# A change to a kernel

A Trainium2 kernel in raw Bass. Each change is traced through the code before it is run; then its result is given, and at the end why.

## The inputs

From the reference program:

~~~python
D_MODEL = 1024
BATCH = 1
SEQ = 512
DEPTH = 2
N_MIXERS = 2
N_HGRN_LAYERS = (DEPTH + 1) // 2
N_DSA_LAYERS = DEPTH // 2
HGRN_EXPAND = 128
HGRN_HEADS = D_MODEL // HGRN_EXPAND
HGRN_DK = HGRN_EXPAND
HGRN_DV = D_MODEL // HGRN_HEADS
HGRN_CHUNK = 32
ATT_HEADS = 16
ATT_HEAD_DIM = D_MODEL // ATT_HEADS
ATT_KV_HEADS = 2
ATT_GROUP = ATT_HEADS // ATT_KV_HEADS
IDX_HEADS = 8
IDX_HEAD_DIM = 64
TOPK_MAX = 256
Q_BLOCK = 128
DSA_SPLITS = (ATT_HEADS * ATT_HEAD_DIM, ATT_KV_HEADS * ATT_HEAD_DIM, ATT_KV_HEADS * ATT_HEAD_DIM,
              IDX_HEADS * IDX_HEAD_DIM, IDX_HEAD_DIM, IDX_HEADS)
DSA_IN_WIDTH = sum(DSA_SPLITS)
REL_BUCKETS = 32
REL_MAX_DIST = 128
D_FF = 2816
CONV_WIDTH = 3
EPS = 1e-6
NEG_BIG = -1e30
TINY = 1e-30
N_MIXERS_2 = 3
GRID_W = 64
N_HEADS = 16
HEAD_DIM = D_MODEL // N_HEADS
N_KV_HEADS = 4
ROPE_THETA = 10000.0
HY_ORDER = 2
HY_EMB_DIM = 33
HY_FILTER_WIDTH = 64
HY_FAST_DECAY = 0.3
HY_SLOW_DECAY = 1.5
HY_TARGET = 1e-2
S5_GROUP = 16
def setup_inputs(seed=0):
    out = dict(first_inputs(seed))
    for name, value in second_inputs(seed + 1).items():
        if name != "x":
            out[name + "_2"] = value
    return out
def setup_inputs(seed=0):
    import zlib
    import numpy as np
    out = dict(_drawn_inputs(seed))
    spreads = {}
    factors = {'rel_bias': 4.501,
     'ffn_conv_b': 3.834,
     'norm1_g_2': 4.652,
     'norm2_g_2': 6.547,
     'final_g_2': 2.957,
     'attn_q_gain_2': 8.0,
     'attn_k_gain_2': 8.0,
     'hy_conv_b_2': 4.749,
     'hy_f_b1_2': 4.105,
     'hy_f_b2_2': 3.017,
     'hy_f_freq_2': 8.0,
     'ffn_conv_b_2': 8.0}
    for name, (base, spread) in spreads.items():
        noise = np.random.default_rng([zlib.crc32(name.encode()), seed]).standard_normal(out[name].shape)
        drawn = base * np.exp(spread * noise) if base else spread * noise
        out[name] = __import__('jax').numpy.asarray(drawn.astype(out[name].dtype))
    for name, factor in factors.items():
        out[name] = (out[name] * factor).astype(out[name].dtype)
    return out
~~~

## The kernel

This version passes the check below. Parts that the changes do not touch are left out, as marked.

~~~python
import math
from contextlib import ExitStack
import numpy as np
import concourse.bass as bass
from concourse import mybir
F = mybir.dt.float32
R = mybir.dt.float32r
ALU = mybir.AluOpType
ACTF = mybir.ActivationFunctionType
AX_X = mybir.AxisListType.X
MUL, ADD, SUB = ALU.mult, ALU.add, ALU.subtract
L = 512
D = 1024
NT = D // 128
# ... lines 15 to 17 left out
EPS = 1e-6
# ... lines 19 to 24 left out
GROUPS = ((0, 4), (4, 8), (8, 11))
ACT_RING = 10
NE, NADA = 4, 7
STAT, OTHER, OB, HB = 7, 3, 3, 7
OBANK = 5
LEVEL_BANKS = (2, 4, 5, 6)
ORDER = [0, 1, 2, 3, None, 4, 5, 6, 7, 8]
LAG = 2
FFN_R = (2, 6, 11, 15)
# ... lines 34 to 40 stand in the diff
def second_bank(r, j):
    return 6 if j == 6 else 3 if NEXT[r][0].startswith("ffn") else 1
def logit_bank(u, e):
# ... lines 44 to 53 left out
ADA = {0: (0, 0, 6), 1: (0, 6, 6), 2: (1, 0, 12)}
# ... lines 55 to 62 left out
    at = 0
# ... lines 64 to 124 left out
    def then_inc(self, sem, by):
        return self
# ... lines 127 to 131 left out
    def wait_ge(self, sem, value):
        if self.e is not None and self.seen.get(sem, 0) < value:
            self.seen[sem] = value
            self.e.wait_ge(sem, value)
    @property
    def matmul(self):
        return self.e.matmul if self.e else nothing
# ... lines 139 to 142 left out
    def activation(self):
        return self.e.activation if self.e else nothing
# ... lines 145 to 151 left out
    def tensor_tensor(self):
        return self.e.tensor_tensor if self.e else nothing
    @property
    def tensor_scalar(self):
        return self.e.tensor_scalar if self.e else nothing
    @property
    def scalar_tensor_tensor(self):
        return self.e.scalar_tensor_tensor if self.e else nothing
# ... lines 160 to 166 left out
    def reciprocal(self):
        return self.e.reciprocal if self.e else nothing
# ... lines 169 to 187 left out
    def mark(self, name, *events, by=1):
        self.total[name] = self.total.get(name, 0) + by
        for event in events:
            self.value[event] = (name, self.total[name])
        self.newest[name.split("_")[0]] = (name, self.total[name])
        return (self.handles[name] if self.handles else None), by
    def end(self, engine, stage):
        self.value["end", stage, engine] = self.newest[engine]
    def at(self, *event):
        if self.counted is None:
            return None, 0
        name, value = self.counted[event]
        return self.handles[name], value
# ... lines 201 to 206 left out
        placed, at = [], 0
# ... lines 208 to 271 left out
def build(nc, A, out):
    ctx = ExitStack()
    with ctx:
        names = [0]
        def sb(shape, dt=F, stack=ctx):
            names[0] += 1
            return stack.enter_context(nc.sbuf_tensor(f"sb{names[0]}", list(shape), dt))
        banks8 = ctx.enter_context(nc.psum_tensor("ps", [128, 8, 512], F))
        ps = [banks8[:, b, :] for b in range(8)]
        FB = (4, 5, 6, 7)
        factor, factor_2 = banks8[:, 4:8, 0:128], banks8[:, 4:8, 128:256]
# ... lines 283 to 290 left out
        ident, ones = sb([128, 128]), sb([128, 128])
        quad = sb([128, 4, L])
        sq, ht = ([quad[:, 2 * i + n, :] for n in range(2)] for i in range(2))
        rb = [sb([128, L]) for _ in range(2)]
        eps, warm = sb([128, 1]), sb([128, 1])
# ... lines 296 to 301 left out
        g1c = sb([128, 8])
        lbt = sb([128, 4, 8])
        scratch = nc.dram_tensor("bias_by_distance", (16, 128, 640), F, kind="Internal")
# ... lines 305 to 307 left out
        with ExitStack() as st:
            H = Memory()
# ... lines 310 to 323 left out
        with ExitStack() as st:
            S = Memory()
# ... lines 326 to 367 left out
        def v(name, i=0, n=1):
            a, m = VEC[name]
            assert i + n <= m
            return vec[:, a + i:a + i + n]
# ... lines 372 to 387 left out
        Y.first = [t.rearrange("p (t c) -> p t c", t=4) for t in (Y.A4b[:, :], acc4[:, :], whf[fw["i"] % NW][:, 0:1024])]
# ... lines 389 to 400 left out
        def conv_weights(n):
            if n in (0, 1):
                wt = lambda tap, tile: v("cw0", 132 * n + 44 * tap + tile)
                bias = lambda tile: v("cb0", 44 * n + tile)
# ... lines 405 to 416 left out
        def alternate(t, n, first, second, step=1):
# ... lines 418 to 427 left out
        mark, at = signals.mark, signals.at
        def pe_program(pe):
            mark, at, end = signals.mark, signals.at, signals.end
            freed = [None] * 8
            def wait_bank(b):
                for event in freed[b] or ():
                    pe.wait_ge(*at(*event))
# ... lines 435 to 447 left out
            def project(sem, key, banks, done, then, tile=None, ready=None, rows=None, cols=(0, 1)):
                it = items[key]
                a, b = w_views(it)
                tile = tile or (lambda k: (hh[:, k, :], hl[:, k, :]))
                rows = rows or range(it["kt"])
                wait_weights(key)
                if rows[0] == 0:
                    for j in cols:
                        wait_bank(banks[j])
                for k in rows:
                    for event in ready(k):
                        pe.wait_ge(*at(*event))
                    for j in cols:
                        bk = banks[j]
                        c = slice(128 * j, 128 * j + 128)
                        last = k == it["kt"] - 1
                        m = product(ps[bk][:, :], [((a[:, k, c], b[:, k, c]), tile(k))], k == 0, last)
                        if last:
                            m.then_inc(*mark(sem, done[j], *([("used", key)] if j == 1 else [])))
                            freed[bk] = then[j]
            def project_half(key, j, half, bank, rows, ready, tile=None):
                it, hs = items[key], HALVES[half]
# ... lines 470 to 479 left out
            def project_tokens(key, c0, n, o, tt, ready):
                a, b = w_views(items[key])
                wait_weights(key)
                c = slice(128 * tt, 128 * tt + 128)
                for k in range(NT):
                    for event in ready(k):
# ... lines 486 to 494 stand in the diff
                pe.wait_ge(*at("inverse", *name))
                for tt in of:
                    p = slice(32 * tt, 32 * tt + 32)
                    wait_bank(FB[tt])
                    m = pe.matmul(ps[FB[tt]][:, to:to + 128], ones[p, :], rb[i][p, 0:128], start=True, stop=True, skip_group_check=True)
                m.then_inc(*mark("pe_stat", ("spread", *name)))
            def normalise(stage, i):
                spread(0, i, (stage,))
                for b in FB:
# ... lines 504 to 517 stand in the diff
                for j in range(2):
                    b = banks[1][j]
                    wait_bank(b)
                    project_half(key, j, 0, b, range(kt), ready, tile).then_inc(*mark(sem, ("res", r, 6 + j, 0)))
                    freed[b] = [("x", r, 6 + j, 0)]
# ... lines 523 to 536 left out
            def token_sums(squares, first, last, of):
                for tt in of:
                    m = pe.matmul(ps[STAT][:, tt:tt + 1], squares[:, 128 * tt:128 * tt + 128], ones[:, 0:1], start=first and tt == 0, stop=last,
                                  skip_group_check=True)
# ... lines 541 to 591 left out
            def halved_start(sem, r, keys, banks, done, then):
                stage, i = NEXT[r]
                ready = lambda half, k: [("h", stage, half, k, "hi"), ("h", stage, half, k, "lo")]
                for k in range(NT):
                    for n in range(2):
                        for j in range(2):
                            if k == 0:
                                wait_bank(banks[n][j])
                            project_half(keys[n], j, 0, banks[n][j], (k,), lambda k: ready(0, k))
                    if k == 2:
                        squared_half(r, 1)
                    elif k == 5:
                        spread_half(stage, i, 1)
                for n in range(2):
                    for k in range(NT):
                        for j in range(2):
                            m = project_half(keys[n], j, 1, banks[n][j], (k,), lambda k: ready(1, k))
# ... lines 609 to 623 stand in the diff
                        late()
                    names = [("res", r, 2 * n + i) for i in range(2)]
                    then = [[("x", r, 2 * n + i)] for i in range(2)]
                    if amid and n == 0:
                        rows, between = amid
                        project(sem, keys[n], banks[n % 2], names, then, tile=tile, ready=ready, rows=range(rows))
                        between()
                        project(sem, keys[n], banks[n % 2], names, then, tile=tile, ready=ready, rows=range(rows, NT))
                    elif n < len(begun):
                        project(sem, keys[n], banks[n % 2], names, then, tile=tile, ready=ready, rows=range(begun[n], NT))
# ... lines 634 to 637 left out
                    elif stats and n == 3:
                        project(sem, keys[n], banks[n % 2], names, then, tile=tile, ready=ready, cols=(0,))
                        squared(4)
                        squared(5)
                        project(sem, keys[n], banks[n % 2], names, then, tile=tile, ready=ready, cols=(1,))
# ... lines 643 to 807 left out
                    residual(sem, r0 + gi, [(stage, "down", gi, j) for j in range(4)], ((0, 1), (4, 5)),
                             lambda k: [("a", n, t0 + k, "hi"), ("a", n, t0 + k, "lo")],
                             tile=lambda k: (N.ah[:, (t0 + k) % ACT_RING, :], N.al[:, (t0 + k) % ACT_RING, :]),
                             stats=last, gain=n == 1, late=ada_last if last and n in ADA else None)
# ... lines 812 to 834 left out
            def attend(stage, logits, value, M, begun=0):
# ... lines 836 to 838 left out
                def turn(u):
                    keys = units[u][2]
                    for e in range(2):
                        b = turn_bank(u, e)
                        pe.wait_ge(*at("scaled", stage, u, e))
                        wait_bank(b)
                        for s in range(keys // 128):
                            c = slice(128 * s, 128 * s + 128)
                            m = pe.transpose(ps[b][:, c], M.P[2 * (u % 4) + e][:, c], ident[:, :])
                        m.then_inc(*mark(sem, ("turned", stage, u, e)))
                        freed[b] = [("pt", stage, u, e)]
                def values_of(u):
# ... lines 851 to 859 left out
                    for s in range(keys // 128):
                        for e in range(2):
                            m = pe.matmul(ps[OBANK][64 * e:64 * e + 64, q], value(j, s), M.PT[e][:, s, q], start=s == 0, stop=s == keys // 128 - 1,
                                          skip_group_check=True)
                    m.then_inc(*mark(sem, ("valued", stage, u), *([("value", stage, j)] if tt == 3 else [])))
                def values(j):
# ... lines 866 to 873 left out
                    for s in range(4):
                        q0 = 128 * s if stage == "dsa" else 0
                        for e in range(2):
                            m = pe.matmul(ps[OBANK][64 * e:64 * e + 64, q0:L], value(j, s), M.PT[e][:, s, q0:L], start=s == 0, stop=s == 3,
                                          skip_group_check=True)
# ... lines 879 to 894 left out
            def dsa():
# ... lines 896 to 951 left out
                    return m
                pe.wait_ge(*at("dv"))
# ... lines 954 to 965 stand in the diff
                def rotate_middle(n):
                    b1, b2 = ((4, 5), (6, 7))[n % 2]
# ... lines 968 to 970 left out
                    pe.wait_ge(*at("rot_sq", n))
# ... lines 972 to 977 left out
                    else:
                        pe.wait_ge(*at("pairs"))
                        for tt in range(4):
                            m = pe.matmul(ps[b1][:, 2 * tt:2 * tt + 2], sq[n % 2][:, 128 * tt:128 * tt + 128], T.pairs[:, :], start=True, stop=True,
                                          skip_group_check=True)
                    m.then_inc(*mark("pe_attn", ("rot_sum", n)))
# ... lines 984 to 986 left out
                    pe.matmul(ps[b2][:, :], T.perm[:, :], T.qg[n % 2][:, :], start=True, stop=True).then_inc(*mark("pe_attn", ("rot_perm", n)))
                    freed[b2] = [("rot_sin", n)]
                def rotate_end(n):
                    pe.wait_ge(*at("inverse", "rot", n))
# ... lines 991 to 997 left out
                    m.then_inc(*mark("pe_stat", ("spread", "rot", n)))
                def turn(new):
                    for n in waiting["end"]:
                        if n < 4:
                            rotate_end(n)
# ... lines 1003 to 1012 stand in the diff
                    if c0 == 0:
                        wait_bank(b)
                    m = project_tokens(("attn", "v"), 0, 256, ps[b][:, c0:c0 + 256], tt, ready)
                    if c0:
                        m.then_inc(*mark("pe_attn", ("av_mm", half), *([("used", ("attn", "v"))] if half else [])))
# ... lines 1018 to 1148 left out
            end("pe", "begin")
            normalise("hgrn", 0)
            hgrn()
# ... lines 1152 to 1158 stand in the diff
            ffn(3)
        def act_program(act):
            mark, at, end = signals.mark, signals.at, signals.end
# ... lines 1162 to 1175 left out
            def ahead(key):
                split(items[key]["i"] + NW)
            def rms(dst, bank, n, done, name):
                act.wait_ge(*at(*done))
                act.activation(dst, ps[bank][:, 0:dst.shape[1]], ACTF.Sqrt, bias=eps[:, 0:1], scale=1024.0 / n).then_inc(
                    *mark("act_stat", ("rms", *name)))
            def shifted(stage, shift, then=None):
                for j in range(NT):
                    t = ht[j % 2]
                    if shift is None:
                        act.wait_ge(*at("t", stage, j))
                        m = act.activation(hh[:, j, :], t[:, :], ACTF.Copy)
                    else:
                        act.wait_ge(*at("t", stage, j))
                        m = act.activation(hh[:, j, :], t[:, :], ACTF.Identity, bias=mod[:, shift + j:shift + j + 1])
                    m.then_inc(*mark("act_h", ("h", stage, j, "hi")))
                if then:
                    ahead(then)
# ... lines 1194 to 1199 stand in the diff
            def normalise(r, then, shift=None):
                stage, i = NEXT[r]
                rms_half(r, 0)
                squares_half(r, 6, 1)
                for half, hs in enumerate(HALVES):
                    for j in range(NT):
                        t, o = ht[j % 2][:, hs], hh[:, j, hs]
                        act.wait_ge(*at("t", stage, half, j))
                        if shift is None:
                            m = act.activation(o, t, ACTF.Copy)
                        else:
                            m = act.activation(o, t, ACTF.Identity, bias=mod[:, shift + j:shift + j + 1])
                        m.then_inc(*mark("act_h", ("h", stage, half, j, "hi"), *([("h", stage, j, "hi")] if half else [])))
                        if half == 0 and j == 1:
                            squares_half(r, 7, 1)
                        elif half == 0 and j == 4:
                            rms_half(r, 1)
                ahead(then)
# ... lines 1218 to 1225 stand in the diff
                for i in ((0, 1) if gain else (0,)):
                    g = v("final_norm", j) if i else 1.0
                    act.wait_ge(*at("x", r, j))
                    dst = (ht if i else sq)[1 if j in (0, 5, 7) else 0]
                    if j >= 6:
                        act.wait_ge(*at("sq_used", r, i, j - 2))
                    elif j == 5:
                        act.wait_ge(*at("sq_used", r, i, None))
                    elif j >= 2:
                        act.wait_ge(*at("acc", r, i, j - 1))
                    act.activation(dst[:, :], x[:, j, :], ACTF.Square, scale=g).then_inc(*mark("act_sq", ("sq", r, i, j)))
# ... lines 1237 to 1279 left out
            def hgrn():
# ... lines 1281 to 1315 left out
                def head_diagonal(h):
# ... lines 1317 to 1320 left out
                    for tt in range(4):
                        act.activation(rb[1][:, 128 * tt:128 * tt + 128], rb[0][:, 128 * (h % 2):128 * (h % 2) + 128], ACTF.Copy,
                                       scale=block_of[:, tt:tt + 1]).then_inc(*mark("act_stat", ("diagonal", h)))
# ... lines 1324 to 1327 left out
                def collect(h, n):
                    act.wait_ge(*at("scores", h, n))
                    if n < 7:
                        act.wait_ge(*at("collect", h, None))
                        bl = 1 << n
                        o, src = (t.rearrange("p (t q) -> p t q", t=4) for t in (H.S[h % 2][:, :], ps[level_bank(h, n)]))
# ... lines 1334 to 1465 left out
            def dsa(before):
                fence(before)
                def load_bias(j):
                    for h in (2 * j, 2 * j + 1):
                        src = bass.AP(tensor=scratch, offset=128 * 640 * h + 127, ap=[[639, 128], [1, 512]])
# ... lines 1471 to 1505 left out
                for c in range(4):
                    for i in range(2):
                        j, b = 2 * c + i, ((0, 1) if c % 2 else (2, 3))[i]
                        act.wait_ge(*at("dq_mm", j))
                        act.activation(S.q[:, j, :], ps[b][:, :], ACTF.Copy, scale=0.125).then_inc(*mark("act_dsa", ("dq", j)))
                    if c < 3:
                        ahead(("dsa", "q", c))
                def soften(u, e):
# ... lines 1514 to 1518 left out
                    act.activation(P, P, ACTF.Exp, bias=S.nm[:, c:c + 1], scale=1.0, accum_out=S.sm[:, c:c + 1]).then_inc(
                        *mark("act_dsa", ("exp", "dsa", u, e)))
                attend("dsa", S, soften)
# ... lines 1522 to 1533 stand in the diff
                def rotate(n, b, gain):
                    i = n % 2
                    act.wait_ge(*at("rot_mm", n))
                    if n >= 2:
                        act.wait_ge(*at("rot_t", n - 2))
                    act.activation(T.qg[i][:, :], ps[b][:, :], ACTF.Copy, scale=gain).then_inc(*mark("act_attn", ("rot_g", n)))
                    if n >= 2:
                        act.wait_ge(*at("rot_sum", n - 2))
                    act.activation(sq[i][:, :], ps[b][:, :], ACTF.Square).then_inc(*mark("act_attn", ("rot_sq", n)))
                def turn(new, banks, gain):
                    for n in waiting:
                        rms(rb[n % 2][:, 0:256] if n < 4 else T.rq[:, 8 * n - 32:8 * n - 24], ((4, 5), (6, 7))[n % 2][0], 64, ("rot_sum", n), ("rot", n))
                    waiting[:] = new
                    for i, n in enumerate(new):
                        rotate(n, banks[i], gain)
# ... lines 1549 to 1570 left out
            def hyena(before):
# ... lines 1572 to 1588 left out
                def tokens(i):
                    for half in range(2):
# ... lines 1591 to 1595 left out
                        src = ps[token_bank(i, half)][:, :].rearrange("p (t c) -> p t c", t=2)
# ... lines 1597 to 1657 left out
            normalise(1, ("hgrn", "out", 3))
            ffn(0, "hgrn")
            normalise(4, ("ffn0", "down", len(GROUPS) - 1, 3))
# ... lines 1661 to 1667 stand in the diff
            normalise(13, ("ffn2", "down", len(GROUPS) - 1, 3), 48)
            hyena("ffn2")
            normalise(14, ("hy", "out", 3), 72)
            ffn(3, "hy")
        def dve_program(dve):
# ... lines 1673 to 1676 left out
            def step(*name):
                return mark("dve_step", name)
# ... lines 1679 to 1685 left out
            def ahead(key):
                after = items[key]["i"] + NW
                if after < len(by_number) and not by_number[after]["special"]:
                    split_low(after)
# ... lines 1690 to 1692 left out
            def inverse(t, name):
                dve.wait_ge(*at("rms", *name))
                dve.reciprocal(t, t).then_inc(*mark("dve_stat", ("inverse", *name)))
            def blocks(t):
                return t.rearrange("p (t q) -> p t q", t=4)
            def shifted(stage, r, gain, shift, then=None, within=None):
                dve.wait_ge(*at("spread", stage))
                for j in range(NT + 1):
                    if j < NT:
                        dve.wait_ge(*at("x", r, j))
                        if j >= 2:
                            dve.wait_ge(*at("h", stage, j - 2, "lo"))
                        dve.scalar_tensor_tensor(blocks(ht[j % 2]), blocks(x[:, j, :]), gain(j), factor, MUL, MUL).then_inc(*mark("dve_h", ("t", stage, j)))
                    if j:
                        k = j - 1
                        dve.wait_ge(*at("h", stage, k, "hi"))
                        t, high = ht[k % 2], hh[:, k, :].bitcast(F)
                        if shift is None:
                            m = dve.tensor_tensor(hl[:, k, :], t[:, :], high, SUB)
                        else:
                            m = dve.scalar_tensor_tensor(hl[:, k, :], t[:, :], mod[:, shift + k:shift + k + 1], high, ADD, SUB)
                        m.then_inc(*mark("dve_h", ("h", stage, k, "lo")))
                        if k == 1 and within:
                            within()
                if then:
                    ahead(then)
            def normalise(stage, i, r, gain, shift=None, then=None, within=None):
                inverse(rb[i][:, 0:128], (stage,))
                shifted(stage, r, gain, shift, then, within)
            ended = {}
            def added(r, j, half):
                banks, scale = ended[r]
                hs, b = HALVES[half], banks[1 - half][j - 6] if r == LAST or half == 0 else second_bank(r, j)
                dve.wait_ge(*at("res", r, j, half))
                dve.wait_ge(*at("x", r - 1, j))
                if scale is None:
                    m = dve.tensor_tensor(x[:, j, hs], x[:, j, hs], ps[b][:, hs], ADD)
                else:
                    m = dve.scalar_tensor_tensor(x[:, j, hs], ps[b][:, hs], mod[:, scale + j:scale + j + 1], x[:, j, hs], MUL, ADD)
# ... lines 1732 to 1743 stand in the diff
                            if j >= 2:
                                dve.wait_ge(*at("h", stage, half, j - 2, "lo"))
                            dve.scalar_tensor_tensor(pieces(ht[j % 2][:, hs]), pieces(x[:, j, hs]), gain(j), own, MUL, MUL).then_inc(
                                *mark("dve_h", ("t", stage, half, j)))
                        if j:
# ... lines 1749 to 1751 left out
                            if shift is None:
                                m = dve.tensor_tensor(hl[:, k, hs], t, high, SUB)
                            else:
                                m = dve.scalar_tensor_tensor(hl[:, k, hs], t, mod[:, shift + k:shift + k + 1], high, ADD, SUB)
# ... lines 1756 to 1764 stand in the diff
                dve.tensor_scalar(g1c[:, :], mod[:, base + 8:base + 16], 1.0, None, ADD).then_inc(*step("g1", stage, 0))
                dve.wait_ge(*at("g1", stage, 0))
                dve.tensor_tensor(g1c[:, :], g1c[:, :], v(gain, 8 * layer, 8), MUL).then_inc(*step("g1", stage, 1))
                dve.wait_ge(*at("g1", stage, 1))
                normalise_halves(r, lambda j: g1c[:, j:j + 1], base, then)
            def accumulate(r, j, gain):
                for i in ((0, 1) if gain else (0,)):
                    one, total = ht if i else sq
                    dve.wait_ge(*at("sq", r, i, j))
                    if j > 1:
                        dve.wait_ge(*at("acc", r, i, j - 1))
                    dve.tensor_tensor(total[:, :], total[:, :], one[:, :], ADD).then_inc(*mark("dve_acc", ("acc", r, i, j)))
            def gained(j, hs, name):
                dve.wait_ge(*at("x", *((LAST, j) if len(name) == 2 else (LAST, *name[1:]))))
                dve.tensor_scalar(xg[:, j, hs], x[:, j, hs], v("final2", j), 32.0, MUL, MUL).then_inc(*mark("dve_x", name))
# ... lines 1780 to 1830 left out
                    dve.tensor_copy(x[:, j, :], ps[j % 4][:, :]).then_inc(*mark("dve_x", ("x", 0, j)))
# ... lines 1832 to 1923 left out
            def ffn(n, before):
# ... lines 1925 to 1927 left out
                scale = None if n < 2 else scale_of(stage)
                fence(before)
                def conv(cv, tile, b, dst, name):
                    dve.wait_ge(*at(name + "_0", n, tile))
                    found = taps(dst, ps[b], offset)
                    for k, (tap, o, i) in enumerate(found):
                        last = k == len(found) - 1
# ... lines 1935 to 1938 left out
                def ada_end(b):
                    layer, b0, blocks = ADA[n]
# ... lines 1941 to 1967 left out
                for gi, (p0, p1) in enumerate(GROUPS):
                    for p in range(p0, p1):
# ... lines 1970 to 1994 left out
                        if gi and p == p0:
                            residual(r0 + gi - 1, ((0, 1), (4, 5)), [(stage, "down", gi - 1, j) for j in range(4)], scale, stats=False)
                            ada(slot)
                            slot += 1
# ... lines 1999 to 2004 stand in the diff
                n, sem = len(units), f"dve_{stage}"
                def finish(j):
                    low(hl[:, j, :], ps[OBANK][:, :], hh[:, j, :], "dve_h", ("h", f"{stage}_o", j))
                for i in range(n + ALAG + 1):
# ... lines 2009 to 2011 left out
                    if 0 <= u < n:
# ... lines 2013 to 2015 left out
                        dve.reciprocal(M.rs[:, c], M.sm[:, c]).then_inc(*mark(sem, ("rs", stage, u)))
# ... lines 2017 to 2030 left out
            def dsa(before):
# ... lines 2032 to 2039 left out
                for tt in range(1, 4):
                    keys, o = 128 * (tt + 1), S.sel[tt]
                    for h in range(8):
                        dve.wait_ge(*at("relu", n))
                        src = S.relu[n % 2][:, 0:keys]
# ... lines 2045 to 2054 left out
                for tt in range(1, 4):
# ... lines 2056 to 2059 left out
                    for k in range(TOPK // 8):
                        dve.wait_ge(*at("left", tt, k))
                        dve.max(S.m8[:, :], o).then_inc(*step("eight", tt, k))
                        dve.wait_ge(*at("eight", tt, k))
                        dve.match_replace(o, S.m8[:, :], o, GONE).then_inc(*step("left", tt, k + 1))
                    dve.wait_ge(*at("left", tt, TOPK // 8))
                    dve.tensor_scalar(S.masked[tt], o, GONE, NEG, ALU.is_gt, MUL).then_inc(*mark("dve_dsa", ("sel", tt)))
                def soften(u):
# ... lines 2068 to 2070 left out
                    for e in range(2):
                        dve.wait_ge(*at("T", 2 * j + e))
                        dve.tensor_tensor_reduce(S.P[c + e][:, 0:keys], ps[logit_bank(u, e)][:, 0:keys],
                                                 S.T[(2 * j + e) % 4][:, 384 - 128 * tt:512], 1.0, -3e38, ADD, ALU.max, S.mx[:, c + e:c + e + 1]).then_inc(
                            *mark("dve_dsa", ("logits_read", "dsa", u, e)))
                    dve.wait_ge(*at("logits_read", "dsa", u, 1))
                    dve.tensor_scalar(S.nm[:, c:c + 2], S.mx[:, c:c + 2], -1.0, None, MUL).then_inc(*mark("dve_dsa", ("max", "dsa", u)))
# ... lines 2078 to 2106 stand in the diff
                def rotate_middle(n):
                    i = n % 2
                    b2 = ((4, 5), (6, 7))[i][1]
                    if n < 4:
                        inverse(rb[i][:, 0:256], ("rot", n))
                    else:
                        r, nr = (t[:, 8 * n - 32:8 * n - 24] for t in (T.rq, T.nrq))
                        inverse(r, ("rot", n))
                        dve.wait_ge(*at("inverse", "rot", n))
                        dve.tensor_scalar(nr, r, -4.0, None, MUL).then_inc(*step("minus", n))
# ... lines 2117 to 2131 left out
                def rotate_end(n):
# ... lines 2133 to 2136 left out
                    two = lambda t: t.rearrange("p (a q) -> p a q", a=2)
                    dve.tensor_tensor(two(T.kr[:, n, :]), two(T.t2[i][:, :]), wide, MUL).then_inc(*mark("dve_attn", ("rot", n)))
                def turn(new):
                    for n in waiting["end"]:
                        if n < 4:
                            rotate_end(n)
                    for n in waiting["middle"]:
                        rotate_middle(n)
                    waiting["end"], waiting["middle"] = waiting["middle"], new
# ... lines 2146 to 2229 left out
                    dve.tensor_tensor(dst[:, 0:2, :].rearrange("p a c -> p (a c)"), e[:, :], ps[bB][:, :], ADD).then_inc(*step(name, "sum", i, ft))
# ... lines 2231 to 2334 left out
            normalise_halves(1, lambda j: v("ffn_norm", j), None, ("hgrn", "out", 3))
            ffn(0, "hgrn")
            normalise_halves(4, lambda j: v("attn_norm", 8 + j), None, ("ffn0", "down", len(GROUPS) - 1, 3))
# ... lines 2338 to 2344 stand in the diff
            modulated(13, 1, "norm1", 0, ("ffn2", "down", len(GROUPS) - 1, 3))
            hyena("ffn2")
            modulated(14, 1, "norm2", 3, ("hy", "out", 3))
            ffn(3, "hy")
        def pool_program(pool):
# ... lines 2350 to 2353 left out
            def low(dst, src, high, sem, name):
                pool.wait_ge(*at(*name, "hi"))
                pool.tensor_tensor(dst, src, high.bitcast(F), SUB).then_inc(*mark(sem, (*name, "lo")))
            def low_weight(key):
                it = by_number[items[key]["i"] + NW]
                n, w = it["kt"] * it["n"], it["w"]
                pool.wait_ge(*at("hi", it["key"]))
                pool.tensor_tensor(wl[w][:, 0:n], raw[it["r"]][:, 0:n], wh[w][:, 0:n].bitcast(F), SUB).then_inc(*mark("pool_lo", ("lo", it["key"])))
# ... lines 2362 to 2385 left out
            def scale(stage, M):
# ... lines 2387 to 2392 left out
            def dsa():
                for key in ("kw",), ("kk",), ("v",), ("q", 0), ("q", 1), ("q", 2):
                    low_weight(("dsa", *key))
                scale("dsa", S)
# ... lines 2397 to 2402 stand in the diff
                fence(before)
                pool.wait_ge(*at("sine", 1))
# ... lines 2405 to 2419 left out
        def sp_program(sp):
# ... lines 2421 to 2454 left out
            for number_ in range(NRAW + NW, w0 + 6):
                weight(number_)
                first = 2 * (number_ - items["hgrn", "fq", 3]["i"])
# ... lines 2458 to 2562 left out
~~~

## The check

Each version is built for the chip and then run in the instruction-level simulator with its race detector on. The run must end, and the outputs must be finite and agree with the reference within bounds. A version can fail by a data race, a semaphore race, a deadlock, NaN or inf, wrong values, a read of memory that it has not written, or a refusal by the build. The simulator fills memory that was never written with NaN and refuses most reads of bytes that still belong to an earlier tile.

## Change 1, to the kernel above

~~~diff
--- before.py
+++ after.py
@@ -34,7 +34,8 @@
 UNITS = {"dsa": [(j, tt, 128 * (tt + 1)) for j in range(8) for tt in range(4)],
          "attn": [(j, tt, L) for j in range(8) for tt in range(4)]}
 ALAG = 3
-NEXT = {1: ("ffn0", 1), 4: ("dsa", 0), 5: ("ffn1", 1), 10: ("ffn2", 0), 13: ("hy", 1), 14: ("ffn3", 0)}
+NEXT = {1: ("ffn0", 1), 4: ("dsa", 0), 5: ("ffn1", 1), 8: ("attn", 1), 10: ("ffn2", 0), 13: ("hy", 1), 14: ("ffn3", 0)}
+TWICE, BOTH, FIRST = 8, (4, 6), (5, 7)
 HALVES = [slice(0, 256), slice(256, 512)]
 LAST, TURNED = 17, ((2, 3), (6, 4))
 BY_UNIT = {"dsa": False, "attn": True}
@@ -486,9 +487,9 @@
                         pe.wait_ge(*at(*event))
                     m = product(o, [((hh[:, k, c], hl[:, k, c]), (a[:, k, c0:c0 + n], b[:, k, c0:c0 + n]))], k == 0, k == NT - 1)
                 return m
-            def sums(bank, squares, first, last, of=range(4)):
+            def sums(bank, squares, first, last, of=range(4), c=0):
                 for tt in of:
-                    m = pe.matmul(ps[bank][32 * tt:32 * tt + 32, 0:128], ones[:, 0:32], squares[:, 128 * tt:128 * tt + 128],
+                    m = pe.matmul(ps[bank][32 * tt:32 * tt + 32, c:c + 128], ones[:, 0:32], squares[:, 128 * tt:128 * tt + 128],
                                   start=first, stop=last, skip_group_check=True)
                 return m
             def spread(to, i, name, of=range(4)):
@@ -504,14 +505,27 @@
                     freed[b] = [("t", stage, 7)]
             def spread_half(stage, i, half):
                 blocks = (2 * half, 2 * half + 1)
+                if stage == "attn":
+                    spread_pair(BOTH[half], rb[i], ("attn", half), blocks)
+                    freed[BOTH[half]] = [("t", stage, half, 7)]
+                    return
                 spread(0, i, (stage, half), blocks)
                 for tt in blocks:
                     freed[FB[tt]] = [("t", stage, half, 7)]
+            def spread_pair(bank, src, name, blocks):
+                pe.wait_ge(*at("inverse", *name))
+                wait_bank(bank)
+                for n, tt in enumerate(blocks):
+                    p = slice(32 * tt, 32 * tt + 32)
+                    m = pe.matmul(ps[bank][:, 128 * n:128 * n + 128], ones[p, :], src[p, 0:128], start=True, stop=True, skip_group_check=True)
+                m.then_inc(*mark("pe_stat", ("spread", *name, blocks[0])))
             def squared_half(r, half):
+                kinds = 2 if r == TWICE else 1
                 for j in (6, 7):
-                    pe.wait_ge(*at("sq", r, 0, j, half))
-                    sums(STAT, sq[j % 2], False, j == NT - 1, (2 * half, 2 * half + 1)).then_inc(
-                        *mark("pe_stat", ("sq_used", r, 0, j, half), *([("stat", r, half)] if j == NT - 1 else [])))
+                    for i in range(kinds):
+                        pe.wait_ge(*at("sq", r, i, j, half))
+                        sums(STAT, (sq, ht)[i][j % 2], False, j == NT - 1, (2 * half, 2 * half + 1), 128 * i).then_inc(
+                            *mark("pe_stat", ("sq_used", r, i, j, half), *([("stat", r, half)] if j == NT - 1 and i == kinds - 1 else [])))
             def halved_end(sem, r, key, banks, ready, tile, squared):
                 kt = items[key]["kt"]
                 stage, i = NEXT[r]
@@ -609,15 +623,21 @@
                             if k == NT - 1:
                                 m.then_inc(*mark(sem, done[n][j], *([("used", keys[n])] if j else [])))
                                 freed[banks[n][j]] = then[n][j]
+                    if r == TWICE and n == 0:
+                        freed[FIRST[1]] = [("rms", "final"), ("sum", 1)]
+                        for half in range(2):
+                            spread_pair(FIRST[half], rb[0], ("final",), (2 * half, 2 * half + 1))
+                            freed[FIRST[half]] = [("x", 9, 7)]
             def residual(sem, r, keys, banks, ready, tile=None, stats=True, gain=False, begun=(), amid=None, late=None):
                 def squared(j):
                     for i in ((0, 1) if gain else (0,)):
                         if j is None:
-                            wait_bank((STAT, OTHER)[i])
+                            if i == 0:
+                                wait_bank(STAT)
                             pe.wait_ge(*at("acc", r, i, 3))
                         else:
                             pe.wait_ge(*at("sq", r, i, j))
-                        sums((STAT, OTHER)[i], (ht if i else sq)[1 if j in (None, 5, 7) else 0], j is None, j == NT - 1).then_inc(
+                        sums(STAT, (ht if i else sq)[1 if j in (None, 5, 7) else 0], j is None and i == 0, j == NT - 1, c=128 * i).then_inc(
                             *mark("pe_stat", ("sq_used", r, i, j), *([("stat", r, i)] if j == NT - 1 else [])))
                 for n in range(4):
                     if late and n == 3:
@@ -954,12 +974,6 @@
                 done_of = attend("dsa", logits, lambda j, s: S.V[:, s, 64 * (j // 4):64 * (j // 4) + 64], S)
                 residual("pe_dsa", 5, [("dsa", "out", j) for j in range(4)], ((0, 1), (4, 5)), done_of, begun=(ALAG + 1,))
                 end("pe", "dsa")
-            def end_and_modulated():
-                freed[OTHER] = [("mean", "attn")]
-                spread(0, 1, ("attn",))
-                spread(128, 0, ("final",))
-                for b in FB:
-                    freed[b] = [("t", "attn", 7), ("x", 9, 7)]
             def attention():
                 ready = lambda k: [("h", "attn", k, "hi"), ("h", "attn", k, "lo")]
                 waiting = dict(middle=[], end=[])
@@ -1003,10 +1017,10 @@
                     for n in waiting["middle"]:
                         rotate_middle(n)
                     waiting["end"], waiting["middle"] = waiting["middle"], new
-                for g in range(2):
-                    project("pe_attn", ("attn", "kk", g), (0, 1) if g else (2, 3), [("rot_mm", 2 * g + i) for i in range(2)],
-                            [[("rot_sq", 2 * g + i)] for i in range(2)], ready=ready)
-                    turn([2 * g, 2 * g + 1])
+                halved_start("pe_attn", TWICE, [("attn", "kk", g) for g in range(2)], ((2, 3), (0, 1)),
+                             [[("rot_mm", 2 * g + i) for i in range(2)] for g in range(2)], [[[("rot_sq", 2 * g + i)] for i in range(2)] for g in range(2)])
+                turn([0, 1])
+                turn([2, 3])
                 for tt in range(4):
                     half, c0 = tt // 2, 256 * (tt % 2)
                     b = 2 + half
@@ -1152,7 +1166,6 @@
             ffn(0)
             dsa()
             ffn(1)
-            end_and_modulated()
             attention()
             ffn(2)
             hyena()
@@ -1194,6 +1207,12 @@
             def rms_half(r, half):
                 stage, i = NEXT[r]
                 p = slice(64 * half, 64 * half + 64)
+                if r == TWICE:
+                    act.wait_ge(*at("sum", half))
+                    act.activation(rb[i][p, 0:128], rb[i][p, 0:128], ACTF.Sqrt, scale=1024.0).then_inc(*mark("act_stat", ("rms", stage, half)))
+                    if half:
+                        rms(rb[0][:, 0:128], STAT, D, ("stat", r, 1), ("final",))
+                    return
                 act.wait_ge(*at("stat", r, half))
                 act.activation(rb[i][p, 0:128], ps[STAT][p, 0:128], ACTF.Sqrt, bias=eps[p, 0:1], scale=1024.0 / D).then_inc(
                     *mark("act_stat", ("rms", stage, half)))
@@ -1218,8 +1237,10 @@
             def squares_half(r, j, half):
                 hs = HALVES[half]
                 act.wait_ge(*at("x", r, j, half))
-                act.wait_ge(*at("sq_used", r, 0, j - 2))
-                act.activation(sq[j % 2][:, hs], x[:, j, hs], ACTF.Square).then_inc(*mark("act_sq", ("sq", r, 0, j, half)))
+                for i in range(2 if r == TWICE else 1):
+                    act.wait_ge(*at("sq_used", r, i, j - 2))
+                    act.activation((sq, ht)[i][j % 2][:, hs], x[:, j, hs], ACTF.Square, scale=v("final_norm", j) if i else 1.0).then_inc(
+                        *mark("act_sq", ("sq", r, i, j, half)))
             def squares(r, j, gain):
                 if j == 4:
                     act.activation(warm[:, :], eps[:, :], ACTF.Sqrt).then_inc(*mark("act_stat"))
@@ -1522,12 +1543,6 @@
                 ahead(("dsa", "q", 3))
                 residual(5, [("dsa", "out", j) for j in range(4)])
                 end("act", "dsa")
-            def end_and_modulated():
-                rms(rb[0][:, 0:128], STAT, D, ("stat", 8, 0), ("final",))
-                act.wait_ge(*at("mean", "attn"))
-                act.activation(rb[1][:, 0:128], rb[1][:, 0:128], ACTF.Sqrt, bias=eps[:, 0:1], scale=1024.0 * 1024.0 / D).then_inc(
-                    *mark("act_stat", ("rms", "attn")))
-                shifted("attn", 0, ("ffn1", "down", len(GROUPS) - 1, 3))
             def attention(before):
                 fence(before)
                 waiting = []
@@ -1661,7 +1676,7 @@
             dsa("ffn0")
             normalise(5, ("dsa", "out", 3))
             ffn(1, "dsa")
-            end_and_modulated()
+            normalise(TWICE, ("ffn1", "down", len(GROUPS) - 1, 3), 0)
             attention("ffn1")
             normalise(10, ("attn", "out", 3), 24)
             ffn(2, "attn")
@@ -1732,12 +1747,18 @@
                 m.then_inc(*mark("dve_x", ("x", r, j, half), *([("x", r, j)] if half else [])))
             def normalise_halves(r, gain, shift, then):
                 stage, i = NEXT[r]
+                if r == TWICE:
+                    both_norms(0)
                 inverse(rb[i][0:64, 0:128], (stage, 0))
                 added(r, 6, 1)
                 for half, hs in enumerate(HALVES):
                     own = banks8[:, FB[2 * half]:FB[2 * half] + 2, 0:128]
                     pieces = lambda t: t.rearrange("p (t q) -> p t q", t=2)
-                    dve.wait_ge(*at("spread", stage, half))
+                    if r == TWICE:
+                        own = pieces(ps[BOTH[half]][:, 0:256])
+                        dve.wait_ge(*at("spread", stage, half, 2 * half))
+                    else:
+                        dve.wait_ge(*at("spread", stage, half))
                     for j in range(NT + 1):
                         if j < NT:
                             dve.wait_ge(*(at("x", r, j) if j < 6 else at("x", r, j, half)))
@@ -1756,9 +1777,14 @@
                             m.then_inc(*mark("dve_h", ("h", stage, half, k, "lo"), *([("h", stage, k, "lo")] if half else [])))
                             if half == 0 and k == 1:
                                 added(r, 7, 1)
-                            elif half == 0 and k == 4:
+                            elif half == 0 and k == 3 and r == TWICE:
+                                both_norms(1)
+                            elif half == 0 and k == (5 if r == TWICE else 4):
                                 inverse(rb[i][64:128, 0:128], (stage, 1))
-                ahead(then)
+                                if r == TWICE:
+                                    inverse(rb[0][:, 0:128], ("final",))
+                if then:
+                    ahead(then)
             def modulated(r, layer, gain, first, then):
                 stage, base = NEXT[r][0], 48 * layer + 8 * first
                 dve.wait_ge(*at("mod", 2 if layer else 1, ADA[2 if layer else 1][2] - 1))
@@ -1999,6 +2025,8 @@
                 gi = len(GROUPS) - 1
                 residual(r0 + gi, ((0, 1), (4, 5)), [(stage, "down", gi, j) for j in range(4)], scale, gain=n == 1,
                          late=ada_rest if n in ADA else None)
+                if n == 1:
+                    both_gains()
                 end("dve", stage)
             def attend(stage, M, soften, begun=0):
                 units = UNITS[stage]
@@ -2078,29 +2106,27 @@
                 attend("dsa", S, soften)
                 residual(5, ((0, 1), (4, 5)), [("dsa", "out", j) for j in range(4)])
                 end("dve", "dsa")
-            def end_and_modulated():
+            def both_gains():
                 dve.wait_ge(*at("mod", 0, ADA[0][2] - 1))
                 dve.tensor_scalar(g1c[:, :], mod[:, 8:16], 1.0, None, ADD).then_inc(*step("g1", "attn", 0))
                 dve.wait_ge(*at("g1", "attn", 0))
                 dve.tensor_tensor(g1c[:, :], g1c[:, :], v("norm1", 0, 8), MUL).then_inc(*step("g1", "attn", 1))
                 dve.wait_ge(*at("g1", "attn", 1))
                 dve.tensor_tensor(g1c[:, :], g1c[:, :], v("final_norm", 0, 8), MUL).then_inc(*step("g1", "attn", 2))
-                one, two = (rb[i][:, 0:128] for i in range(2))
-                inverse(one, ("final",))
-                dve.wait_ge(*at("inverse", "final"))
-                dve.wait_ge(*at("stat", 8, 1))
-                dve.tensor_tensor(two, one, ps[OTHER][:, 0:128], MUL).then_inc(*step("mean", "half"))
-                dve.wait_ge(*at("mean", "half"))
-                dve.tensor_tensor(two, two, one, MUL).then_inc(*mark("dve_stat", ("mean", "attn")))
-                dve.wait_ge(*at("rms", "attn"))
-                dve.reciprocal(two, two).then_inc(*step("second"))
-                dve.wait_ge(*at("second"))
-                dve.scalar_tensor_tensor(two, two, 32.0, one, MUL, MUL).then_inc(*mark("dve_stat", ("inverse", "attn")))
-                dve.wait_ge(*at("g1", "attn", 2))
-                dve.wait_ge(*at("spread", "final"))
-                shifted("attn", 8, lambda j: g1c[:, j:j + 1], 0, ("ffn1", "down", len(GROUPS) - 1, 3))
+            def both_norms(half):
+                p = slice(64 * half, 64 * half + 64)
+                t = rb[NEXT[TWICE][1]][p, 0:128]
+                dve.wait_ge(*at("stat", TWICE, half))
+                dve.tensor_scalar(t, ps[STAT][p, 0:128], EPS / D, EPS * EPS, MUL, ADD).then_inc(*step("sum_first", half))
+                dve.wait_ge(*at("sum_first", half))
+                dve.scalar_tensor_tensor(t, ps[STAT][p, 128:256], 1.0 / D, t, MUL, ADD).then_inc(*mark("dve_stat", ("sum", half)))
+            def first_norm():
+                dve.wait_ge(*at("spread", "final", 2))
+                dve.wait_ge(*at("spread", "final", 0))
+                own = banks8[:, FIRST[0]:FIRST[1] + 1:2, 0:256]
+                two = lambda t: t.rearrange("p (a q) -> p a q", a=2)
                 for j in range(NT):
-                    dve.scalar_tensor_tensor(blocks(x[:, j, :]), blocks(x[:, j, :]), v("final_norm", j), factor_2, MUL, MUL).then_inc(*mark("dve_x", ("x", 9, j)))
+                    dve.scalar_tensor_tensor(two(x[:, j, :]), two(x[:, j, :]), v("final_norm", j), own, MUL, MUL).then_inc(*mark("dve_x", ("x", 9, j)))
             def attention(before):
                 fence(before)
                 waiting = dict(middle=[], end=[])
@@ -2338,7 +2364,9 @@
             dsa("ffn0")
             normalise_halves(5, lambda j: v("ffn_norm", 8 + j), None, ("dsa", "out", 3))
             ffn(1, "dsa")
-            end_and_modulated()
+            dve.wait_ge(*at("g1", "attn", 2))
+            normalise_halves(TWICE, lambda j: g1c[:, j:j + 1], 0, None)
+            first_norm()
             attention("ffn1")
             modulated(10, 0, "norm2", 3, ("attn", "out", 3))
             ffn(2, "attn")
@@ -2397,6 +2425,7 @@
                 low_weight(("dsa", "q", 3))
                 end("pool", "dsa")
             def attention():
+                low_weight(("ffn1", "down", len(GROUPS) - 1, 3))
                 scale("attn", T)
                 end("pool", "attn")
             def hyena(before):
~~~

### Trace

1. The diff, hunk by hunk.
 - Constants: `NEXT` gains `8: ("attn", 1)`; `TWICE, BOTH, FIRST = 8, (4, 6), (5, 7)`.
 - PE `sums`: column offset `c`.
 - PE `spread_half`/`spread_pair`: banks 4 and 6, two blocks each, columns 0:256.
 - PE `squared_half`: both square kinds, into STAT (bank 7) columns 0:128 and 128:256.
 - PE `halved_start`: the final spread into banks 5 and 7 after key 0.
 - PE `squared`: one bank 7, start only for i 0.
 - PE attention: `kk` 0 and 1 go through `halved_start`, banks (2,3) and (0,1).
 - ACT: `rms_half`, `squares_half`, and `normalise(TWICE, ...)` in place of `end_and_modulated`.
 - DVE: `both_gains`, `both_norms`, `first_norm`, `normalise_halves`.
 - Pool: one `low_weight` more.

2. Do the two sums sharing bank 7 clear each other? `squared(None)` runs i=0 with start=True on quadrants 0 to 3, then i=1 with `j is None and i == 0` False. The clear covers the whole bank on the quadrant, so columns 128:256 have clear bits and are overwritten. All later sums have start=False. This closes on the Trainium skill's PSUM page, which allows one clearing matmul with disjoint columns after it.

3. Is the algebra the same? With S1 and S2 the plain and gained sums, `both_norms` forms S1·EPS/D + EPS² + S2/D. The old chain gave the product of two inverse roots, 1/sqrt(S2/D + EPS·(S1/D + EPS)), which is the same. Sqrt with scale 1024 and a reciprocal gives 1/32 of it; the spread contracts 32 equal rows of `ones` and restores 32. The values agree. `g1c` carries 1+mod, norm1 and final_norm, as before, and x is still unscaled because `first_norm` follows `normalise_halves`.

4. Engines reading bank 7. `both_norms(0)` reads partitions 0:64 while PE's `squared_half(r, 1)` writes quadrants 2 and 3: different quadrants. `both_norms(1)` waits `("stat", 8, 1)`. ACT reads the whole bank only after `at("sum", 1)`, so DVE's reads have ended. Each new DVE instruction has at most one PSUM tensor input: `ps[STAT][p, 128:256]` beside `t` in SBUF, both starting at the same partition. Legal.

5. Can the halves deadlock? PE k=0 needs bank 1, freed by `x(8,7,1)`, which DVE writes at half 0, k=1; it needs only h 0 and 1. PE k=2 runs `squared_half(r,1)`; ACT's square 7 comes at j=1. DVE k=3 waits `stat(8,1)`, with t 4 already issued and lo 2 done. ACT at j=4 takes t 4, then waits `sum 1`, then computes the final rms. DVE at k=5 waits hi 5, which ACT writes after that, then both inverses. PE k=5 needs lo 5, written just before those inverses. DVE half 1 waits `("spread","attn",1,2)`, marked with blocks[0]=2. No cycle.

6. Names: `spread_pair` marks `("spread","attn",0,0)`, `("spread","attn",1,2)`, `("spread","final",0)` and `("spread","final",2)`; the DVE waits use exactly these.

7. `ht` now holds gained squares and `t`. Square 6 half 1 lies in `ht[0][:, 256:512]`; t of half 0 writes columns 0:256, after stat 0. t of half 1 waits a spread that depends on `stat(8,1)`, hence on PE's reads. The squares wait `sq_used(r, i, j-2)` for both i. Closed.

8. Bank reuse between engines. Bank 4 held `res 6` half 0; `wait_bank(4)` precedes the spread. Bank 6 holds the second half of row 6. Its `freed` entry is set in lines left out, so that is not judged. Bank 7 gets `freed = [("rms","final"),("sum",1)]` before its spread; banks 5 and 7 are then freed by `x(9,7)`, which `first_norm` marks. `rb[0]` is read by the final spread before any `rot_sum` that lets ACT overwrite it.

9. Two PE writes in one bank. Old `spread` used `wait_bank(FB[tt])` and `ps[FB[tt]][:, to:to + 128]` with `ones[p, :]`, p = 32tt:32tt+32. Each row tile had its own bank; even the second spread at column 128 kept block tt in bank FB[tt]. The new line is `pe.matmul(ps[bank][:, 128 * n:128 * n + 128], ones[p, :], src[p, 0:128], ...)`, with one bank for both n.
 - Half 0: tt=0 uses operand partitions 0:32 and writes bank 4 columns 0:128; tt=1 uses partitions 32:64 and writes bank 4 columns 128:256. Both outputs cover all 128 partitions, so all four quadrants.
 - Half 1: rows 64:96 and 96:128, both into bank 6.
 - Final: the same in banks 5 and 7.

 The contraction is 32 rows, so these are row tiles (0,0) and (32,0). The Trainium skill's TensorE page says matmuls on different row groups run concurrently, about 4 ns apart.

10. Does queue order save it? Matmuls start and complete in order, but they overlap. The Trainium skill's PSUM page states that different row tiles cannot access one bank at the same time, that software must synchronise them, and that two such writes into one bank × quadrant raise the collision error at four or more fp32 columns. Here each write has 128. The only waits are before the loop (`inverse`, `wait_bank`), and the increment is on the last matmul only. Nothing separates n=0 from n=1, and disjoint columns do not help.

11. Does the printed code suggest that the rule matters? `factor = banks8[:, 4:8, 0:128]` spends four banks on 512 columns. `head_diagonal` builds four masked copies through `block_of`, which fits spreading with a full 128-row contraction. Both fit a kernel keeping row tiles in separate banks. The rotation spread stands in lines left out, so whether it pairs tiles in a bank cannot be told.

12. Remaining places. `first_norm` reads `banks8[:, 5:8:2, 0:256]`, banks 5 and 7, matching tokens 0:256 and 256:512. In attention, `turn([0,1])` then `turn([2,3])` gives the same order of middles as before. Pool's `low_weight` waits `hi`, and DVE's `ahead` is dropped by `then=None`, so the low half appears to be written once. The item number depends on NW, in lines left out. `both_gains` comes before `end("dve", ...)`, which only moves the fence later.

13. Weighing: sums, names, waits and values close. What remains is the unguarded pair of row-tiled matmuls in one bank and the same quadrants, first met in bank 4 at the half 0 spread. It happens on every schedule, since the two stand back to back on PE. The forecast is a PSUM bank conflict. The doubt is whether the simulator models overlap of row tiles within PE; if it does not, the version should pass.

Verdict before the run: it fails with a data race (chance of passing: 45 in 100).

### Result

The version failed with a data race.

~~~text
PsumBankConflict: PSUM bank conflict (core 0): PE WRITE(ps) and the earlier PE WRITE(ps) both use PSUM bank 4, partitions 0-31, and nothing orders them: the earlier instruction is PE instruction #6434 and engine PE is only synchronized with PE instructions through #6418. PSUM collision: two Tensor Engine matmuls from different row tiles (stationary operands at SBUF partitions 0 and 32, tiling mode 32x128) write the same PSUM bank quadrant (partitions 0-127 and 0-127) without ordering. The PE array runs different row tiles of one tiling mode concurrently; on trn2 this is NRT error 1004 (PSUM_COLLISION) at 4 or more fp32 columns per matmul and silently wrong sums at 1-2 columns.
Prior Instruction I-17161 :  PE Matmult wait:S[dve_x]>=77 out=[dt.float32@ps_set+2048:[[4096, 128], [1, 128]]] in=[dt.float32@sb26_set:[[512, 32], [1, 128]], dt.float32@sb23_set:[[128, 32], [1, 128]]] start_tensor_calc=True stop_tensor_calc=True tile_size=(32, 128) tile_position=(0, 0) 
Current Instruction I-17162 :  PE Matmult out=[dt.float32@ps_set+2176:[[4096, 128], [1, 128]]] in=[dt.float32@sb26_set+16384:[[512, 32], [1, 128]], dt.float32@sb23_set+4096:[[128, 32], [1, 128]]] start_tensor_calc=True stop_tensor_calc=True tile_size=(32, 128) tile_position=(32, 0)  update:S[pe_stat]++1
~~~

## Trying a fix

Steps 9 and 10 found this: I-17161 and I-17162 are `spread_pair`'s two matmuls of half 0, from SBUF partitions 0 and 32, both into bank 4 (`ps` offsets 2048 and 2176). This repair makes PE wait for the first to complete.

~~~diff
--- before.py
+++ after.py
@@ -517,4 +517,7 @@
                 wait_bank(bank)
                 for n, tt in enumerate(blocks):
+                    if n:
+                        m.then_inc(*mark("pe_stat", ("apart", *name, tt)))
+                        pe.wait_ge(*at("apart", *name, tt))
                     p = slice(32 * tt, 32 * tt + 32)
                     m = pe.matmul(ps[bank][:, 128 * n:128 * n + 128], ones[p, :], src[p, 0:128], start=True, stop=True, skip_group_check=True)
~~~

The first matmul now increments `pe_stat` and PE waits for that count, so the second starts after its write. All four calls, into banks 4, 6, 5 and 7, get this. The old event still belongs to the second matmul, so DVE's waits hold. Four counts are added and renumbered by `mark`; the wait cannot deadlock, since its matmul is already issued. The remaining risk is a hidden fault in later bank reuse or the halved flow, which rests partly on left-out lines. Chance of passing: 77 in 100.

The patched version passed the check.

The run confirms that the patch cures the fault: inside `spread_pair`, the second matmul now waits for the first, and no later fault showed in the simulator; the patched version was not run on a chip. The order is no more than one bank per pair needs. It gives up the overlap of the two row tiles.

## Why change 1 failed

The rule is that of the PSUM page cited in step 10: software must order two row tiles of one tiling mode that write one bank and quadrant, and disjoint columns are no protection within a quadrant. A chip would meet this fault too: the page measures error 1004 at four or more fp32 columns, and each write here has 128. Before the change, `ps[FB[tt]]` gave each row tile its own bank.

The trace in hindsight. The forecast was right. Steps 9 and 10 decided it, and they hold. The doubt in step 13, whether the simulator models overlapping row tiles within PE, is settled by the message: it does. The pass of the patched version supports the closures of steps 2 to 8 in the simulator only. Step 11's reading of `head_diagonal` was a guess and carried no weight. Step 8 leaves bank 6's `freed` entry and step 12 leaves NW to lines left out.

To carry over. When a change packs outputs of matmuls of one tiling mode whose operands start at different 32-partition row groups into one PSUM bank and quadrant, check for a wait on the first matmul's completion or an explicit drain before the second, even if the columns are disjoint. When such a wait is added, check that the consumer waits for the last matmul of the group.
